# A change to a kernel

A Trainium2 kernel in raw Bass. Each change is traced through the code before it is run; then its result is given, and at the end why.

## The inputs

From the reference program:

~~~python
D_MODEL = 2048
BATCH = 1
SEQ = 512
DEPTH = 2
CHUNK = 64
N_MEM = 256
N_A_LAYERS = DEPTH // 2
N_B_LAYERS = DEPTH - N_A_LAYERS
D_RNN = 3 * D_MODEL // 4
RNN_BLOCK = 128
N_RNN_BLOCKS = D_RNN // RNN_BLOCK
CONV_WIDTH = 4
LRU_C = 8.0
SB_HEAD_DIM = 128
D_SB = 3 * D_MODEL // 4
N_SB_HEADS = D_SB // SB_HEAD_DIM
N_MEM_HEADS = 4
MEM_HEAD_DIM = 128
D_MEM = N_MEM_HEADS * MEM_HEAD_DIM
D_MIX = D_RNN + D_MEM
Q_BLOCK = 128
EPS = 1e-6
kernel_name = "yoco_rglru_stickbreaking_memory_trunk"
_drawn_inputs = setup_inputs
def setup_inputs(seed: int = 0) -> dict:
    key = jax.random.key(seed)
    ks = jax.random.split(key, 24)
    f32 = jnp.float32
    def normal(k, shape, scale):
        return jax.random.normal(k, shape, f32) * scale
    def gain(k, shape):
        return 1.0 + 0.02 * jax.random.normal(k, shape, f32)
    a_pow = jax.random.uniform(ks[13], (N_A_LAYERS, D_RNN), f32, 0.9, 0.999)
    s = a_pow ** (1.0 / LRU_C)
    lru_lambda = jnp.log(s) - jnp.log1p(-s)
    return {
        "x": normal(ks[0], (BATCH, SEQ, D_MODEL), 1.0),
        "mem": normal(ks[1], (BATCH, N_MEM, D_MODEL), 1.0),
        "mem_norm": gain(ks[2], (D_MODEL,)),
        "w_mem_kv": normal(ks[3], (DEPTH, D_MODEL, 2 * D_MEM), D_MODEL ** -0.5),
        "norm_a": gain(ks[4], (N_A_LAYERS, D_MODEL)),
        "w_in_a": normal(ks[5], (N_A_LAYERS, D_MODEL, 2 * D_RNN + 2 * D_MEM), D_MODEL ** -0.5),
        "conv_w": normal(ks[6], (N_A_LAYERS, CONV_WIDTH, D_RNN), CONV_WIDTH ** -0.5),
        "conv_b": normal(ks[7], (N_A_LAYERS, D_RNN), 0.01),
        "w_rec_gate": normal(ks[8], (N_A_LAYERS, N_RNN_BLOCKS, RNN_BLOCK, RNN_BLOCK), RNN_BLOCK ** -0.5),
        "b_rec_gate": normal(ks[9], (N_A_LAYERS, D_RNN), 0.01),
        "w_in_gate": normal(ks[10], (N_A_LAYERS, N_RNN_BLOCKS, RNN_BLOCK, RNN_BLOCK), RNN_BLOCK ** -0.5),
        "b_in_gate": normal(ks[11], (N_A_LAYERS, D_RNN), 0.01),
        "lru_lambda": lru_lambda,
        "w_out_a": normal(ks[12], (N_A_LAYERS, D_MIX, D_MODEL), D_MIX ** -0.5),
        "kv_norm": gain(ks[14], (D_MODEL,)),
        "w_kv": normal(ks[15], (D_MODEL, 2 * D_SB), D_MODEL ** -0.5),
        "norm_b": gain(ks[16], (N_B_LAYERS, D_MODEL)),
        "w_in_b": normal(ks[17], (N_B_LAYERS, D_MODEL, 2 * D_SB + 2 * D_MEM), D_MODEL ** -0.5),
        "w_out_b": normal(ks[18], (N_B_LAYERS, D_SB + D_MEM, D_MODEL), (D_SB + D_MEM) ** -0.5),
        "final_norm": gain(ks[19], (D_MODEL,)),
    }
def setup_inputs(seed=0):
    import zlib
    import numpy as np
    out = dict(_drawn_inputs(seed))
    spreads = {}
    factors = {'mem_norm': 8.0,
     'norm_a': 6.601,
     'b_rec_gate': 8.0,
     'b_in_gate': 8.0,
     'kv_norm': 8.0,
     'norm_b': 8.0,
     'final_norm': 2.916}
    for name, (base, spread) in spreads.items():
        noise = np.random.default_rng([zlib.crc32(name.encode()), seed]).standard_normal(out[name].shape)
        drawn = base * np.exp(spread * noise) if base else spread * noise
        out[name] = __import__('jax').numpy.asarray(drawn.astype(out[name].dtype))
    for name, factor in factors.items():
        out[name] = (out[name] * factor).astype(out[name].dtype)
    return out
~~~

## The kernel

This version passes the check below. Parts that the changes do not touch are left out, as marked.

~~~python
from contextlib import ExitStack
import concourse.bass as bass
from concourse import mybir
P = 128
T = 512
D = 2048
NK = D // P
KS = 4
C = 512
NT = T // P
M = 256
NMB = M // P
# ... lines 13 to 15 left out
MH = 4
EPS = 1e-6
LRU_C = 8.0
SCALE = float(P) ** -0.5
CONV = 4
G_MEM = 0
G_A = 4
G_OUTA = 12
# ... lines 24 to 29 stand in the diff
F32 = mybir.dt.float32
F32R = mybir.dt.float32r
ALU = mybir.AluOpType
ACT = mybir.ActivationFunctionType
AX_X = mybir.AxisListType.X
def in_column(q):
    return (q // 2) * C + (q % 2) * DR if q < 2 * NPAIR else 2 * DR + (q - 2 * NPAIR) * C
class Chain:
    def __init__(self, eng, sem):
        self.eng, self.sem, self.base, self.n = eng, sem, 0, 0
    def mark(self, ins):
        ins.then_inc(self.sem, 1)
        self.n += 1
        return self.base + self.n
    def wait(self, value):
        self.eng.wait_ge(self.sem, value)
    def link(self, ins):
        self.wait(self.mark(ins))
    def enter(self, i, per):
        self.total = self.base + self.n
        self.base, self.n, self.per = self.total + i * per, 0, per
# ... lines 51 to 53 left out
def trunk(nc, x, x_t, mem, mem_t, gain_cols, chan_cols, w_mem_kv, w_in_a, w_rec_gate, w_in_gate,
# ... lines 55 to 57 left out
    x_tv = x_t.rearrange("(c k p) t -> c p k t", k=4, p=P)
    mem_tv = mem_t.rearrange("(c k p) t -> c p k t", k=4, p=P)
    out_v = out.rearrange("b (t p) n -> (b p) t n", p=P)
    wa, woa, wb, wob = w_in_a[0], w_out_a[0], w_in_b[0], w_out_b[0]
    y_dram = nc.dram_tensor("y_scratch", [NK, P, T], F32, kind="Internal").ap()
# ... lines 63 to 68 stand in the diff
            return ctx.enter_context(nc.sbuf_tensor(name, shape, dt))
        def sem(name):
            return ctx.enter_context(nc.semaphore(name))
        act_hi = sb("act_hi", [P, NK, T], F32R)
        act_lo = sb("act_lo", [P, NK, T], F32R)
        w_hi = sb("w_hi", [P, 2, KS, C], F32R)
        w_lo = sb("w_lo", [P, 2, KS, C], F32R)
        w_raw = sb("w_raw", [P, 2, KS, C])
        f_at = nc.sbuf_base
        f_raw = sb("f_raw", [P, 2, 4, C])
        memt_hi = act_hi[:, 8:16, :].rearrange("p a (b m) -> p (a b) m", m=M)
        memt_lo = act_lo[:, 8:16, :].rearrange("p a (b m) -> p (a b) m", m=M)
        km = sb("km", [P, 2, MH, M])
        vm = sb("vm", [P, 2, NMB, MH * P])
        XR = 4 * (T + 4)
# ... lines 84 to 86 left out
        xr = work[:, 0:XR].rearrange("p (b t) -> p b t", b=4)
        def block(n):
            return work[:, XR + 2048 * n:XR + 2048 * (n + 1)]
        def four(n):
            return block(n).rearrange("p (b t) -> p b t", b=4)
        def split_at(name, shape, n, offset=0):
            at = f_at if n is None else work_at + 4 * (XR + 2048 * n)
            return nc.alloc_sbuf_tensor_at(name, shape, F32R, offset=at + 4 * offset)
        xc, ra, ig, th, gg, sg = four(0), four(1), four(2), four(3), four(4), four(5)
        stage = four(7)
# ... lines 97 to 103 left out
        keep, beta = four(0), four(1)
# ... lines 105 to 113 left out
        mv_lo = split_at("mv_lo", [P, 2, NMB, P], 0, 1536)
        pm = work[:, 0:1024].rearrange("p (t m) -> p t m", t=NT)
        pmt_hi = split_at("pmt_hi", [P, NMB, T], 2)
        pmt_lo = split_at("pmt_lo", [P, NMB, T], 2, 1024)
        mo = four(3)
# ... lines 119 to 124 stand in the diff
        m_beta = sb("m_beta", [P, P])
        rstd_bc = sb("rstd_bc", [P, T])
        gains = sb("gains", [P, 64])
        chan = sb("chan", [P, 96])
        x_nat = work[:, XR + 2048:XR + 5 * 2048].rearrange("p (t n) -> p t n", t=NT)
        mem_nat = work[:, XR + 5 * 2048:XR + 7 * 2048].rearrange("p (t n) -> p t n", t=NMB)
        diag = four(7)
# ... lines 132 to 135 left out
        ss = sb("ss", [P, 4, 4])
        ms = sb("ms", [P, 4])
        rms = sb("rms", [P, 4])
        rstd = sb("rstd", [P, 4])
        rstd_m = sb("rstd_m", [P, 4])
        mx = sb("mx", [P, 4])
        nmx = sb("nmx", [P, 4])
        rsum = sb("rsum", [P, 4])
        rinv = sb("rinv", [P, 4])
        main = ctx.enter_context(nc.psum_tensor("main", [P, 4, C], F32))
        aux = ctx.enter_context(nc.psum_tensor("aux", [P, 4, C], F32))
# ... lines 147 to 154 left out
        hi_ready = sem("hi_ready")
        lo_ready = sem("lo_ready")
        slab_done = sem("slab_done")
        bank_done = sem("bank_done")
        bank_free = sem("bank_free")
        fill_tr = sem("fill_tr")
        fill_hi = sem("fill_hi")
        fill_lo = sem("fill_lo")
# ... lines 163 to 167 left out
        ms_ready = sem("ms_ready")
# ... lines 169 to 184 left out
        h_stored = sem("h_stored")
# ... lines 186 to 202 left out
        mkv_lo = sem("mkv_lo")
# ... lines 204 to 209 left out
        xc_high = sem("xc_high")
        xc_low = sem("xc_low")
        mo_done = sem("mo_done")
        mo_read = sem("mo_read")
        h2_loaded = sem("h2_loaded")
# ... lines 215 to 222 stand in the diff
        @blk.sync
        def _(sp):
            def load_slab(G, j, src, rows=None):
                if not (isinstance(G, int) and 4 * G + j < 2):
                    sp.wait_ge(lo_ready, 4 * (4 * G + j - 1))
                sp.dma_start(w_raw[:, j % 2, :, :],
                             src[C * j:C * (j + 1), :].rearrange("(k p) n -> p k n", p=P)
                             ).then_inc(w_loaded[j % 2], 16)
            def load_fill(f, src, width=C):
                if f >= 2:
                    sp.wait_ge(fill_lo, 4 * (f - 1))
                sp.dma_start(f_raw[:, f % 2, :, 0:width], src).then_inc(f_loaded[f % 2], 16)
            def load_in(w, G0):
                def group(G, col):
                    for j in range(4):
                        load_slab(G, j, w[:, bass.ds(col, C)])
                for j in range(4):
                    load_slab(G0, j, w[:, 0:C])
                    if G0 == G_A and j == 0:
                        load_fill(F_X + 3, x_tv[3])
                    if G0 == G_A and j < 2:
                        sp.dma_start(x_nat[:, 2 + j, :], x_v[:, 2 + j, :]).then_inc(nat_loaded[2], 16)
# ... lines 245 to 250 left out
            for k in range(2):
                sp.dma_start(w_raw[:, 0, k, :], w_0[:, k, :]).then_inc(w_first[k], 16)
            sp.dma_start(f_raw[:, 0, 1:4, 0:M], mem_tv[0, :, 1:4, :]).then_inc(f_loaded[0], 16)
            sp.dma_start(w_raw[:, 0, 2:4, :], w_0[:, 2:4, :]).then_inc(w_loaded[0], 16)
            for m in range(4):
                for j in range(4):
# ... lines 257 to 260 left out
                    if m == 0 and j == 1:
                        sp.dma_start(chan[:], chan_cols).then_inc(chan_loaded, 16)
                    if 4 * m + j in (3, 4):
                        t = 4 * m + j - 3
                        sp.dma_start(mem_nat[:, t, :], mem_v[:, t, :]).then_inc(nat_loaded[0], 16)
# ... lines 266 to 269 left out
                    if m == 3 and j in (1, 3):
                        sp.dma_start(x_nat[:, j // 2, :], x_v[:, j // 2, :]).then_inc(nat_loaded[1], 16)
            load_in(wa, G_A)
            def load_out(w, G0, y, f0, ystart):
                for j in range(4):
                    sp.wait_ge(y_stored, ystart + 16 * (j + 1))
                    load_fill(f0 + j, y[4 * j:4 * j + 4].rearrange("k p t -> p k t"))
                    load_slab(G0, j, w[:, 0:C])
            load_out(woa, G_OUTA, y_dram, F_YA, 0)
            with sp.Fori(0, 3) as i:
                for j in range(4):
                    load_slab(i + (G_OUTA + 1), j, woa[:, bass.ds(C * i + C, C)])
            for j in range(4):
                sp.wait_ge(h_stored, 16 * (j + 1))
                load_fill(F_H + j, h_v[:, :, C * j:C * j + C])
                load_slab(G_KV, j, w_kv[:, 0:C])
            with sp.Fori(0, 5) as i:
                for j in range(4):
# ... lines 288 to 296 stand in the diff
                    sp.dma_start(out_v[:, t, 1024 * half:1024 * half + 1024],
                                 h2[:, t, 2 * half:2 * half + 2].rearrange("p c n -> p (c n)")).then_inc(out_stored, 16)
            sp.wait_ge(out_stored, 16 * 2 * NT)
        @blk.gpsimd
        def _(pool):
# ... lines 302 to 305 left out
            nc.gpsimd.memset(xr[:, :, 0:3], 0.0).then_inc(const_step, 1)
            pool.wait_ge(const_step, 5)
            nc.gpsimd.affine_select(out=ident[:], in_=ident[:], compare_op=ALU.not_equal, fill=1.0, base=0,
                                    pattern=[[-1, P]], channel_multiplier=1).then_inc(const_ready, 1)
            nc.gpsimd.affine_select(out=m_keep[:], in_=m_keep[:], compare_op=ALU.is_ge, fill=0.0, base=0,
# ... lines 311 to 320 stand in the diff
                if not (isinstance(G, int) and 4 * G + j < 2):
                    act.wait_ge(slab_done, 4 * G + j - 1)
                act.wait_ge(w_loaded[j % 2], 16 * (2 * G + j // 2 + 1))
                for k in range(KS):
                    s = 1.0 if gain is None else gain[:, KS * j + k:KS * j + k + 1]
                    nc.scalar.activation(w_hi[:, j % 2, k, :], w_raw[:, j % 2, k, :], ACT.Copy, scale=s
                                         ).then_inc(hi_ready, 1)
            def split_next(G, j, gain, next_gain=None):
                if j < 3:
                    split(G, j + 1, gain)
                else:
                    split(G + 1, 0, next_gain)
            def fill(f, c, dst, nt, freed=None):
                act.wait_ge(f_loaded[f % 2], 16 * (f // 2 + 1))
                act.wait_ge(fill_hi, 4 * f)
                for t in range(nt):
                    nc.scalar.activation(junk[:, t, :], f_raw[:, f % 2, t, :], ACT.Square, accum_out=ss[:, t, c:c + 1])
                if freed is not None:
                    act.wait_ge(slab_done, freed)
                for k in range(4):
                    act.wait_ge(fill_tr, 4 * (f - F_H) + k + 1)
                    nc.scalar.activation(dst[:, 4 * c + k, :], aux[:, k, 0:P * nt], ACT.Copy).then_inc(fill_hi, 1)
            def fill_t(f, c, dst, width, freed=None):
                act.wait_ge(f_loaded[f % 2], 16 * (f // 2 + 1))
                if freed is not None:
                    act.wait_ge(slab_done, freed)
                nc.scalar.activation(dst[:, 4 * c:4 * c + 4, :], f_raw[:, f % 2, :, 0:width], ACT.Copy
                                     ).then_inc(fill_hi, 4)
            def squares_of(rows, t):
                for c in range(4):
                    last = nc.scalar.activation(four(0)[:, c, :], rows[:, t, C * c:C * c + C], ACT.Square,
                                                accum_out=ss[:, t, c:c + 1])
                last.then_inc(sumsq_ready, 1)
            def fill_y(f, c, freed):
                act.wait_ge(f_loaded[f % 2], 16 * (f // 2 + 1))
                act.wait_ge(slab_done, freed)
                for k in range(4):
                    nc.scalar.activation(act_hi[:, 4 * c + k, :], f_raw[:, f % 2, k, :], ACT.Copy).then_inc(fill_hi, 1)
# ... lines 359 to 361 left out
            def keys_out(L):
                act.wait_ge(kmt_done, L + 1)
                for n in range(2):
                    last = nc.scalar.activation(km[:, L, 2 * n:2 * n + 2, :],
# ... lines 366 to 407 left out
            def mem_scores(L, n):
                act.wait_ge(nmx_ready, 4 * L + n + 1)
                for t in range(NT):
                    last = nc.scalar.activation(pm[:, t, :], aux[:, t // 2, M * (t % 2):M * (t % 2) + M], ACT.Exp,
# ... lines 412 to 466 left out
            with act.Fori(0, NPAIR) as i:
                for q in range(2):
                    G = 2 * i + (G_A + 1 + q)
                    for j in range(4):
# ... lines 471 to 492 left out
                        if slot == 3:
                            act.wait_ge(gates_read, 4 * i + 4)
                            for b in range(4):
                                nc.scalar.activation(th[:, b, :], ra[:, b, :], ACT.Tanh,
                                                     scale=c_pos[:, bass.ds(4 * i + b, 1)])
                            for b in range(4):
                                nc.scalar.activation(ra[:, b, :], ra[:, b, :], ACT.Exp,
                                                     scale=c_neg[:, bass.ds(4 * i + b, 1)]).then_inc(decay_ready, 1)
# ... lines 501 to 591 left out
            with act.Fori(0, NPAIR) as i:
                for q in range(2):
                    G = 2 * i + (G_B + 1 + q)
                    for j in range(4):
# ... lines 596 to 617 left out
                        if 4 * q + j == 7:
                            store_y(y2_dram, i, i + 5)
# ... lines 620 to 622 left out
            mem_branch(1, G_B + 7, g_b, 8, y2_dram, F_YB)
            def load_h2(c):
                act.dma_start(h2[:, :, c, :], h_v[:, :, C * c:C * c + C]).then_inc(h2_loaded, 16)
            act.wait_ge(y_stored, 128)
            for c in range(4):
                load_h2(c)
            act.dma_start(fgain, final_norm.rearrange("(a n) -> a n", a=1).broadcast_to([P, D])).then_inc(h2_loaded, 16)
            for j in (2, 3):
                split_next(G_OUTB, j, None)
            def squares(c, t):
# ... lines 633 to 660 stand in the diff
            V = nc.vector
            def split(G, j, gain=None, hooks=()):
                for k in range(KS):
                    if k in hooks:
                        hooks[k]()
                    dve.wait_ge(hi_ready, 4 * (4 * G + j) + k + 1)
                    lo, hi = w_lo[:, j % 2, k, :], w_hi[:, j % 2, k, :].bitcast(F32)
                    if gain is None:
                        ins = V.tensor_tensor(lo, w_raw[:, j % 2, k, :], hi, ALU.subtract)
                    else:
                        ins = V.scalar_tensor_tensor(lo, w_raw[:, j % 2, k, :], gain[:, KS * j + k:KS * j + k + 1], hi,
                                                     ALU.mult, ALU.subtract)
                    ins.then_inc(lo_ready, 1)
            def split_next(G, j, gain, next_gain=None, hooks=()):
                if j < 3:
                    split(G, j + 1, gain, hooks)
                else:
                    split(G + 1, 0, next_gain, hooks)
            def fill(f, c, hi, lo, nt):
                for k in range(4):
                    dve.wait_ge(fill_hi, 4 * f + k + 1)
                    V.tensor_tensor(lo[:, 4 * c + k, :], aux[:, k, 0:P * nt], hi[:, 4 * c + k, :].bitcast(F32),
                                    ALU.subtract).then_inc(fill_lo, 1)
            def fill_t(f, c, hi, lo, width):
                dve.wait_ge(fill_hi, 4 * f + 4)
                V.tensor_tensor(lo[:, 4 * c:4 * c + 4, :], f_raw[:, f % 2, :, 0:width],
                                hi[:, 4 * c:4 * c + 4, :].bitcast(F32), ALU.subtract).then_inc(fill_lo, 4)
# ... lines 688 to 690 left out
            def fill_y(f, c):
                for k in range(4):
                    dve.wait_ge(fill_hi, 4 * f + k + 1)
                    V.tensor_tensor(act_lo[:, 4 * c + k, :], f_raw[:, f % 2, k, :],
                                    act_hi[:, 4 * c + k, :].bitcast(F32), ALU.subtract).then_inc(fill_lo, 1)
# ... lines 696 to 728 left out
            def mem_out(m):
                for b in range(NMB):
# ... lines 731 to 734 left out
                    dst = stage[:, b, :] if m % 2 == 0 else vm[:, m // 2, b, :]
# ... lines 736 to 769 left out
            def rstd_rows(n):
                inverse_root(n, rstd)
                for t in range(NT):
                    last = V.tensor_scalar(diag[:, t, 0:P], ident[:], rstd[:, t:t + 1], None, ALU.mult)
# ... lines 774 to 787 left out
            def mem_norm_probs(L, n):
                dve.wait_ge(p_exp, 4 * L + n + 1)
                ch.link(V.reciprocal(rinv[:], rsum[:]))
                for t in range(NT):
                    last = V.tensor_scalar(pm[:, t, :], pm[:, t, :], rinv[:, t:t + 1], None, ALU.mult)
# ... lines 793 to 856 left out
            with dve.Fori(0, NPAIR) as i:
                ch.enter(i, 2 * (2 + 2 * (CONV - 2)) + 2 + 6)
                for q in range(2):
                    G = 2 * i + (G_A + 1 + q)
                    for j in range(4):
                        slot = 4 * q + j
                        split_next(G, j, g_a, g_a)
                        if slot in (0, 1):
# ... lines 865 to 872 left out
                            for tap in range(1, CONV):
                                for b in two:
                                    ch.wait(at[b])
                                    ins = V.scalar_tensor_tensor(xc[:, b, :], xr[:, b, tap:tap + T],
# ... lines 877 to 946 left out
            def kv_out(n, G, keys):
                for b in range(4):
                    bank(G, b)
                    if keys:
                        ins = V.tensor_tensor(stage[:, b, :], main[:, b, :], rstd_bc[:], ALU.mult)
# ... lines 952 to 979 left out
            with dve.Fori(0, NPAIR) as i:
                ch.enter(i, PER_B)
                for q in range(2):
                    G = 2 * i + (G_B + 1 + q)
                    for j in range(4):
                        h, second, slot = (4 * q + j) // 2, j % 2, 4 * q + j
# ... lines 986 to 1016 left out
                        if second:
# ... lines 1018 to 1022 left out
                            elif h == 2:
                                V.tensor_tensor(gg[:, h, :], aux[:, 0, :], gg[:, h, :], ALU.mult)
                            else:
                                V.tensor_tensor(gg[:, h, :], aux[:, 0, :], gg[:, h, :], ALU.mult).then_inc(y_ready, 1)
                        if slot == 3:
                            gate_out(G, 2)
                            gate_out(G, 3)
                        if slot == 7:
# ... lines 1031 to 1037 left out
            mem_branch(1, G_B + 7, g_b, F_YB)
            for j in (2, 3):
                split_next(G_OUTB, j, None)
            dve.wait_ge(h2_loaded, 16 * 5)
            def h2_out(c, t):
                bank(G_OUTB + c, t)
# ... lines 1044 to 1067 stand in the diff
                dve.wait_ge(rms_ready, 4 + t)
                ch.link(V.reciprocal(r, a))
                ch.link(V.scalar_tensor_tensor(a, r, m, r, ALU.mult, ALU.mult))
# ... lines 1071 to 1078 stand in the diff
            def three_passes(o, a, b, first=True, final=True):
                TE.matmul(o, a[0], b[0], start=first, stop=False)
                TE.matmul(o, a[0], b[1], start=False, stop=False)
                return TE.matmul(o, a[1], b[0], start=False, stop=final)
            def slab(G, j, form, hooks=()):
                hooks = dict(hooks)
                p = j % 2
                nt = NMB if form == "M" else 4
                for t in range(nt):
                    if t in hooks:
                        hooks[t]()
                    if form == "M":
                        o = main[:, 2 * (G % 2) + t, :]
                        if j == 0 and G >= 2:
                            pe.wait_ge(bank_free, 2 * G + t - 3)
                    else:
                        o = main[:, t, :]
                        if j == 0:
                            pe.wait_ge(bank_free, 4 * G + t - 11)
                    for k in range(KS):
                        kk = KS * j + k
                        if t == 0:
                            pe.wait_ge(lo_ready, 4 * (4 * G + j) + k + 1)
                        if form == "M" and t == 0 and G == 0 and j == 0:
                            pe.wait_ge(fill_lo, k + 1)
                        w = (w_hi[:, p, k, :], w_lo[:, p, k, :])
                        if form == "M":
                            a, b = (memt_hi[:, kk, P * t:P * t + P], memt_lo[:, kk, P * t:P * t + P]), w
                        elif form == "N":
                            a, b = (act_hi[:, kk, P * t:P * t + P], act_lo[:, kk, P * t:P * t + P]), w
                        else:
                            a, b = [x[:, P * t:P * t + P] for x in w], (act_hi[:, kk, :], act_lo[:, kk, :])
                        last = three_passes(o, a, b, kk == 0, kk == NK - 1)
                    if j == 3 and t < nt - 1:
                        last.then_inc(bank_done, 1)
                last.then_inc(slab_done, 1)
            def transpose_fill(f, nt, before=None):
# ... lines 1116 to 1118 left out
                for k in range(4):
                    for t in range(nt):
                        last = TE.transpose(aux[:, k, P * t:P * t + P], f_raw[:, f % 2, t, P * k:P * k + P], ident[:])
# ... lines 1122 to 1131 left out
            def keys_transposed(L):
# ... lines 1133 to 1135 left out
                for h in range(MH):
                    for b in range(NMB):
                        last = TE.transpose(aux[:, h // 2, M * (h % 2) + P * b:M * (h % 2) + P * b + P],
# ... lines 1139 to 1145 left out
            def rstd_row(n):
                pe.wait_ge(diag_ready, n)
                for t in range(NT):
                    last = TE.matmul(aux[:, 3, P * t:P * t + P], ones[:], diag[:, t, 0:P], start=True, stop=True)
                last.then_inc(bc_done, 1)
            def gates(i, b):
# ... lines 1152 to 1156 left out
                for n in range(2):
                    last = three_passes(aux[:, 2 * (b % 2) + n, :], (gate_hi[:, n, b, :], gate_lo[:, n, b, :]),
                                        (xc_hi[:, b, :], xc_lo[:, b, :]))
                last.then_inc(gates_done, 1)
            def mem_scores(L, n):
# ... lines 1162 to 1168 left out
                for t in range(NT):
                    last = three_passes(aux[:, t // 2, M * (t % 2):M * (t % 2) + M],
# ... lines 1171 to 1173 left out
            def mem_transposed(L, n):
# ... lines 1175 to 1177 left out
                for m in range(NMB):
                    for t in range(NT):
                        last = TE.transpose(aux[:, 2 + m, P * t:P * t + P], pm[:, t, P * m:P * m + P], ident[:])
                last.then_inc(pt_done, 1)
            def mem_values(L, n):
                pe.wait_ge(pt_lo, 2 * (4 * L + n) + 2)
                for m in range(NMB):
                    last = three_passes(aux[:, 2, :], (mv_hi[:, n % 2, m, :], mv_lo[:, n % 2, m, :]),
# ... lines 1186 to 1247 left out
            def stick_transposed(i, h):
                pe.wait_ge(w_ready, 4 * (4 * i + h) + 4)
                for k in range(NT):
                    bank, at = ((1, 0), (2, 0), (3, 0), (2, 384))[k]
                    for t in range(k, NT):
                        o = aux[:, bank, at + P * (t - k):at + P * (t - k) + P]
                        c = T - P * (t + 1) + P * k
                        last = TE.transpose(o, beta[:, t, c:c + P], ident[:])
                last.then_inc(wt_done, 1)
            def stick_values(i, h):
                pe.wait_ge(wt_low, 3 * (4 * i + h) + 3)
                order = [(0, 0), (0, 1), (0, 2), (3, 0), (1, 0), (3, 1), (1, 1), (3, 2), (1, 2), (2, 0), (2, 1), (2, 2)]
                for k, n in order:
                    at = (0, 512, 1024, 896)[k]
                    v = kv[:, h % 2, (2, 2, 3)[n], P * k:P * k + P]
                    w = (wt_hi, wt_lo, wt_hi)[n][:, at:at + T - P * k]
                    last = TE.matmul(aux[:, 0, P * k:T], v, w, start=(k, n) == order[0], stop=(k, n) == order[-1])
                last.then_inc(o_done, 1)
            for j in range(4):
                slab(G_B, j, "T")
            with pe.Fori(0, NPAIR) as i:
                for q in range(2):
                    for j in range(4):
                        h = 2 * q + j // 2
                        if j % 2 == 0:
                            hooks = {(1 if h == 0 else 0): lambda: stick_scores(i, h)}
                        else:
                            late = 1 if h == 0 else 0
# ... lines 1276 to 1296 stand in the diff
    from concourse.bass_utils import run_bass_kernel_spmd
    nc = bacc.Bacc("TRN2", target_bir_lowering=False, num_devices=1, dynamic_dma_scratch_size=1024)
    def columns(v):
        return np.asarray(v).reshape(-1, P).T
# ... lines 1301 to 1311 left out
    for name, v in data.items():
        a = np.ascontiguousarray(v)
        arrays[f"in_{name}"] = a
        args[name] = nc.dram_tensor(f"in_{name}", a.shape, mybir.dt.from_np(a.dtype), kind="ExternalInput").ap()
# ... lines 1316 to 1319 left out
~~~

## The check

Each version is built for the chip and then run in the instruction-level simulator with its race detector on. The run must end, and the outputs must be finite and agree with the reference within bounds. A version can fail by a data race, a semaphore race, a deadlock, NaN or inf, wrong values, a read of memory that it has not written, or a refusal by the build. The simulator fills memory that was never written with NaN and refuses most reads of bytes that still belong to an earlier tile.

## Change 1, to the kernel above

~~~diff
--- before.py
+++ after.py
@@ -24,6 +24,12 @@
 G_KV = 16
 G_B = 22
 G_OUTB = 30
+G_PAIR = G_OUTB + 2
+U_PAIR = 4 * G_PAIR
+N_PAIR = 14
+HALF = T // 2
+KQ = NK // 2
+P_1, P_2, P_5, P_7, P_6, P_3, P_4 = range(7)
 F_MEM, F_X, F_YA, F_H, F_YB = 0, 4, 8, 12, 16
 WT_WIDTH = (512, 512, 256)
 Z_ORDER = ((1, 3, 0), (0, 2, 384), (2, 2, 0), (3, 1, 0))
@@ -63,6 +69,10 @@
     y2_dram = nc.dram_tensor("y2_scratch", [NK, P, T], F32, kind="Internal").ap()
     h_dram = nc.dram_tensor("h_scratch", [T, D], F32, kind="Internal").ap()
     h_v = h_dram.rearrange("(t p) n -> p t n", p=P)
+    wq = {(r, c): wob[KQ * P * r:KQ * P * (r + 1), C * (2 + c):C * (3 + c)] for r in range(2) for c in range(2)}
+    sums_dram = nc.dram_tensor("weight_sums", [4, KQ * P, C], F32, kind="Internal").ap()
+    b11, b12, b21, b22 = wq[0, 0], wq[0, 1], wq[1, 0], wq[1, 1]
+    t1, t2, t3, t4 = (sums_dram[n] for n in range(4))
     kv_dram = nc.dram_tensor("kv_scratch", [NB, P, 4, T], F32, kind="Internal").ap()
     with ExitStack() as ctx:
         def sb(name, shape, dt=F32):
@@ -119,6 +129,16 @@
         junk = four(0)
         h2 = work[:, XR:XR + 4 * 2048].rearrange("p (t c n) -> p t c n", t=NT, c=4)
         fgain = block(4)
+        pair_raw = [w_raw[:, 0], w_raw[:, 1], four(5), four(6)]
+        s1 = block(7)[:, 0:1024].rearrange("p (t n) -> p t n", t=2)
+        s3 = block(7)[:, 1024:2048].rearrange("p (t n) -> p t n", t=2)
+        sq_junk = xr
+        def quad(rows):
+            return rows.rearrange("p (k t) -> p k t", k=KQ)
+        q_a21 = quad(km[:].rearrange("p l h m -> p (l h m)"))
+        q_a12 = quad(vm[:].rearrange("p l b m -> p (l b m)"))
+        q_a22, q_a11 = (quad(f_raw[:, n].rearrange("p b c -> p (b c)")) for n in range(2))
+        s_1, s_3, s_2, s_4 = q_a22, q_a21, q_a11, q_a12
         ident = sb("ident", [P, P])
         ones = sb("ones", [P, P])
         m_keep = sb("m_keep", [P, P])
@@ -215,8 +235,16 @@
         sq_ready = sem("sq_ready")
         scaled = [sem("scaled0"), sem("scaled1")]
         scale_ready = sem("scale_ready")
-        last_gain = sem("last_gain")
-        pregain = sem("pregain")
+        pair_loaded = [sem(f"pair_loaded{n}") for n in range(4)]
+        quad_loaded = [sem(f"quad_loaded{n}") for n in range(4)]
+        sums_made = sem("sums_made")
+        sum_ready = sem("sum_ready")
+        sum_hi = sem("sum_hi")
+        sum_lo = sem("sum_lo")
+        first_tile = sem("first_tile")
+        p1_copied = sem("p1_copied")
+        p5_read = sem("p5_read")
+        quadrant = sem("quadrant")
         out_stored = sem("out_stored")
         dve_chain = sem("dve_chain")
         blk = ctx.enter_context(nc.Block())
@@ -288,9 +316,33 @@
                     load_slab(i + (G_KV + 1), j, w_kv[:, bass.ds(C * i + C, C)])
             load_in(wb, G_B)
             load_out(wob, G_OUTB, y2_dram, F_YB, 64)
-            with sp.Fori(0, 3) as i:
-                for j in range(4):
-                    load_slab(i + (G_OUTB + 1), j, wob[:, bass.ds(C * i + C, C)])
+            def load_quad(n, dst, k0, tok):
+                sp.dma_start(dst, y2_dram[k0:k0 + KQ, :, tok:tok + HALF].rearrange("k p t -> p k t")
+                             ).then_inc(quad_loaded[n], 16)
+            def load_pair(u):
+                w = (b11, b21, t1, t3, t2, b22, t4)[u // 2]
+                if u < 2:
+                    sp.wait_ge(lo_ready, 4 * (U_PAIR + u - 1))
+                if u >= 4:
+                    sp.wait_ge(lo_ready, 4 * (U_PAIR + u - 3))
+                sp.dma_start(pair_raw[u % 4], w[C * (u % 2):C * (u % 2 + 1), :].rearrange("(k p) n -> p k n", p=P)
+                             ).then_inc(pair_loaded[u % 4], 16)
+            for j in range(4):
+                load_slab(G_OUTB + 1, j, wob[:, C:2 * C])
+                if j == 0:
+                    sp.wait_ge(mkv_lo, 2 * MH)
+                    load_quad(0, q_a21, 0, HALF)
+                    sp.wait_ge(fill_lo, 4 * (F_YB + 3))
+                    load_quad(1, q_a22, KQ, HALF)
+                if j == 1:
+                    sp.wait_ge(fill_lo, 4 * (F_YB + 4))
+                    load_quad(2, q_a11, 0, 0)
+                    load_quad(3, q_a12, KQ, 0)
+                if j >= 2:
+                    load_pair(j)
+            sp.wait_ge(sums_made, 16 * 32)
+            for u in (0, 1, *range(4, N_PAIR)):
+                load_pair(u)
             for t in range(NT):
                 for half in range(2):
                     sp.wait_ge(scaled[half], t + 1)
@@ -311,10 +363,24 @@
                                     pattern=[[1, P]], channel_multiplier=-1).then_inc(const_ready, 1)
             nc.gpsimd.affine_select(out=m_beta[:], in_=m_beta[:], compare_op=ALU.is_gt, fill=0.0, base=0,
                                     pattern=[[-1, P]], channel_multiplier=1).then_inc(const_ready, 1)
-            for t in range(NT):
-                pool.wait_ge(sq_ready, 12 + t + 1)
-                nc.gpsimd.tensor_tensor(h2[:, t, 3, :], h2[:, t, 3, :], fgain[:, 3 * C:4 * C], ALU.mult
-                                        ).then_inc(last_gain, 1)
+            def move(dst, src, op):
+                for r in range(4):
+                    rows = slice(2 * P * r, 2 * P * r + 2 * P)
+                    pool.dma_start(dst[rows], src[rows], accum_op=op).then_inc(sums_made, 16)
+            pool.wait_ge(h_stored, 64)
+            move(t1, b11, ALU.bypass)
+            move(t3, b12, ALU.bypass)
+            pool.wait_ge(sums_made, 16 * 8)
+            move(t1, b12, ALU.add)
+            move(t3, b22, ALU.add)
+            pool.wait_ge(sums_made, 16 * 16)
+            move(t2, t1, ALU.bypass)
+            pool.wait_ge(sums_made, 16 * 20)
+            move(t2, b22, ALU.add)
+            pool.wait_ge(sums_made, 16 * 24)
+            move(t4, t2, ALU.bypass)
+            pool.wait_ge(sums_made, 16 * 28)
+            move(t4, b21, ALU.add)
         @blk.scalar
         def _(act):
             def split(G, j, gain=None):
@@ -633,28 +699,85 @@
                 act.wait_ge(bank_free, 4 * (G_OUTB + c) + t - 7)
                 if t == 0 and c:
                     act.wait_ge(sq_ready, 4 * c)
-                nc.scalar.activation(stage[:, t, :], h2[:, t, c, :], ACT.Square, accum_out=ss[:, t, c:c + 1]
+                nc.scalar.activation(sq_junk[:, t, 0:T], h2[:, t, c, :], ACT.Square, accum_out=ss[:, t, c:c + 1]
                                      ).then_inc(sq_ready, 1)
-            for n in range(1, 4):
-                for j in range(4):
-                    if not (n == 3 and j == 3):
-                        split_next(G_OUTB + n, j, None)
-                    if n == 3 and j == 2:
-                        nc.scalar.activation(nmx[:], rms[:], ACT.Sqrt)
-                    if j == 0:
-                        for t in range(NT):
-                            squares(n - 1, t)
+            def pair_split(u):
+                act.wait_ge(slab_done, U_PAIR + u - 1)
+                act.wait_ge(pair_loaded[u % 4], 16 * (u // 4 + 1))
+                for k in (0, 2):
+                    nc.scalar.activation(w_hi[:, u % 2, k:k + 2, :], pair_raw[u % 4][:, k:k + 2, :], ACT.Copy
+                                         ).then_inc(hi_ready, 2)
+            def sum_split(s, k0, tok):
+                for k in (0, 4):
+                    nc.scalar.activation(act_hi[:, k0 + k:k0 + k + 4, tok:tok + HALF], s[:, k:k + 4, :], ACT.Copy
+                                         ).then_inc(sum_hi, 1)
+            def product_copy(i, banks, dst, copied):
+                for t in range(2):
+                    if t == 0:
+                        act.wait_ge(first_tile, i + 1)
+                    else:
+                        act.wait_ge(slab_done, U_PAIR + 2 * i + 2)
+                    nc.scalar.activation(dst[:, t, :], banks[:, t, :], ACT.Copy).then_inc(copied, 1)
+            def quadrant_squares(n, row, col):
+                for t in range(2):
+                    act.wait_ge(quadrant, 2 * n + t + 1)
+                    slot = 2 * (n % 2) + t
+                    act.wait_ge(sq_ready, 8 + 2 * n + t - 3)
+                    at = 3 if n >= 2 else 2
+                    nc.scalar.activation(sq_junk[:, slot, 0:T], h2[:, 2 * row + t, 2 + col, :], ACT.Square,
+                                         accum_out=ss[:, 2 * row + t, at:at + 1]).then_inc(sq_ready, 1)
+            for j in range(4):
+                if j < 3:
+                    split(G_OUTB + 1, j + 1)
+                else:
+                    pair_split(0)
+                    act.wait_ge(sum_ready, 1)
+                    sum_split(s_1, 0, HALF)
+                if j == 0:
+                    for t in range(NT):
+                        squares(0, t)
+            pair_split(1)
             for t in range(NT):
-                squares(3, t)
-                if t == 0:
-                    act.wait_ge(ms_ready, 4)
+                squares(1, t)
+            pair_split(2)
+            product_copy(P_1, aux[:, 0:2, :], s1, p1_copied)
+            pair_split(3)
+            act.wait_ge(sum_ready, 3)
+            sum_split(s_2, 0, 0)
+            pair_split(4)
+            pair_split(5)
+            sum_split(s_3, KQ, 0)
+            pair_split(6)
+            pair_split(7)
+            act.wait_ge(sum_ready, 4)
+            sum_split(s_4, 0, HALF)
+            quadrant_squares(0, 0, 0)
+            pair_split(8)
+            pair_split(9)
+            pair_split(10)
+            pair_split(11)
+            nc.scalar.activation(nmx[:], rms[:], ACT.Sqrt)
+            pair_split(12)
+            quadrant_squares(1, 1, 1)
+            pair_split(13)
+            def row_root(t):
                 act.wait_ge(sq_ready, 12 + t + 1)
                 nc.scalar.activation(rms[:, t:t + 1], ss[:, t, 3:4], ACT.Sqrt, bias=mx[:, t:t + 1], scale=1.0 / D
                                      ).then_inc(rms_ready, 1)
+            def row_scale(t):
                 act.wait_ge(scale_ready, t + 1)
-                act.wait_ge(last_gain, t + 1)
-                o = h2[:, t, 2:4, :]
-                nc.scalar.activation(o, o, ACT.Copy, scale=rstd[:, t:t + 1]).then_inc(scaled[1], 1)
+                o = h2[:, t, 0:2, :]
+                nc.scalar.activation(o, o, ACT.Copy, scale=rstd[:, t:t + 1]).then_inc(scaled[0], 1)
+            quadrant_squares(2, 0, 1)
+            act.wait_ge(ms_ready, 4)
+            for t in (0, 1):
+                row_root(t)
+            for t in (0, 1):
+                row_scale(t)
+            quadrant_squares(3, 1, 0)
+            for t in (2, 3):
+                row_root(t)
+                row_scale(t)
         @blk.vector
         def _(dve):
             ch = Chain(dve, dve_chain)
@@ -1044,24 +1167,101 @@
                 V.tensor_tensor(h2[:, t, c, :], main[:, t, :], h2[:, t, c, :], ALU.add).then_inc(bank_free, 1)
             for t in range(NT):
                 h2_out(0, t)
-            for c in range(1, 4):
-                for j in range(4):
-                    if not (c == 3 and j == 3):
-                        split_next(G_OUTB + c, j, None)
-                    if j == 1:
-                        for t in range(NT):
-                            dve.wait_ge(sq_ready, 4 * (c - 1) + t + 1)
-                            V.tensor_tensor(h2[:, t, c - 1, :], h2[:, t, c - 1, :], fgain[:, C * (c - 1):C * c],
-                                            ALU.mult).then_inc(pregain, 1)
-                if c < 3:
+            def pair_split(u):
+                for k in (0, 2):
+                    dve.wait_ge(hi_ready, 4 * (U_PAIR + u) + k + 2)
+                    V.tensor_tensor(w_lo[:, u % 2, k:k + 2, :], pair_raw[u % 4][:, k:k + 2, :],
+                                    w_hi[:, u % 2, k:k + 2, :].bitcast(F32), ALU.subtract).then_inc(lo_ready, 2)
+            def sum_split(n, s, k0, tok):
+                for k in (0, 4):
+                    dve.wait_ge(sum_hi, 2 * n + k // 4 + 1)
+                    V.tensor_tensor(act_lo[:, k0 + k:k0 + k + 4, tok:tok + HALF], s[:, k:k + 4, :],
+                                    act_hi[:, k0 + k:k0 + k + 4, tok:tok + HALF].bitcast(F32), ALU.subtract
+                                    ).then_inc(sum_lo, 1)
+            def pregain(c, t):
+                V.tensor_tensor(h2[:, t, c, :], h2[:, t, c, :], fgain[:, C * c:C * c + C], ALU.mult)
+            def product_tile(i, t):
+                if t == 0:
+                    dve.wait_ge(first_tile, i + 1)
+                else:
+                    dve.wait_ge(slab_done, U_PAIR + 2 * i + 2)
+            r11, r12, r21, r22 = (h2[:, 2 * r:2 * r + 2, 2 + c, :] for r in range(2) for c in range(2))
+            p_1, p_2, p_5, p_7 = aux[:, 0:2, :], aux[:, 2:4, :], main[:, 0:2, :], main[:, 2:4, :]
+            p_6, p_3, p_4 = p_1, p_2, p_5
+            for j in range(4):
+                if j < 3:
+                    split(G_OUTB + 1, j + 1)
+                else:
+                    pair_split(0)
+                    sum_split(0, s_1, 0, HALF)
+                if j == 0:
+                    dve.wait_ge(quad_loaded[0], 16)
+                    dve.wait_ge(quad_loaded[1], 16)
+                    V.tensor_tensor(s_1, q_a21, q_a22, ALU.subtract).then_inc(sum_ready, 1)
+                if j == 1:
+                    dve.wait_ge(sq_ready, 4)
                     for t in range(NT):
-                        h2_out(c, t)
-            dve.wait_ge(pregain, 12)
+                        pregain(0, t)
+                    dve.wait_ge(quad_loaded[2], 16)
+                    V.tensor_tensor(s_3, q_a11, q_a21, ALU.subtract).then_inc(sum_ready, 1)
+                if j == 2:
+                    dve.wait_ge(sum_ready, 2)
+                    V.tensor_tensor(s_2, s_1, q_a11, ALU.subtract).then_inc(sum_ready, 1)
+                    dve.wait_ge(sum_ready, 3)
+                    dve.wait_ge(quad_loaded[3], 16)
+                    V.tensor_tensor(s_4, q_a12, s_2, ALU.add).then_inc(sum_ready, 1)
+            for t in range(NT):
+                h2_out(1, t)
+            pair_split(1)
+            pair_split(2)
+            dve.wait_ge(sq_ready, 8)
+            pregain(1, 0)
+            pregain(1, 1)
+            pair_split(3)
+            sum_split(1, s_2, 0, 0)
+            pair_split(4)
+            dve.wait_ge(p1_copied, 2)
+            ch.link(V.tensor_tensor(r11, r11, s1, ALU.add))
+            pair_split(5)
+            sum_split(2, s_3, KQ, 0)
+            pair_split(6)
+            for t in range(2):
+                product_tile(P_2, t)
+                V.tensor_tensor(r11[:, t, :], p_2[:, t, :], r11[:, t, :], ALU.add).then_inc(quadrant, 1)
+            pair_split(7)
+            sum_split(3, s_4, 0, HALF)
+            pair_split(8)
+            product_tile(P_5, 1)
+            ch.mark(V.tensor_tensor(r22, p_5, r22, ALU.add))
+            V.tensor_tensor(r12, p_5, r12, ALU.add).then_inc(p5_read, 1)
+            dve.wait_ge(p5_read, 1)
+            pair_split(9)
+            pregain(1, 2)
+            pregain(1, 3)
+            pair_split(10)
+            pair_split(11)
+            product_tile(P_6, 1)
+            ch.link(V.tensor_tensor(s1, p_6, s1, ALU.add))
+            ch.link(V.tensor_tensor(s3, p_7, s1, ALU.add))
+            ch.mark(V.tensor_tensor(r12, r12, s1, ALU.subtract))
+            for t in range(2):
+                V.tensor_tensor(r22[:, t, :], r22[:, t, :], s3[:, t, :], ALU.subtract).then_inc(quadrant, 1)
+            pair_split(12)
+            ch.link(V.tensor_tensor(r21, r21, s3, ALU.add))
+            dve.wait_ge(sq_ready, 10)
+            pregain(2, 0)
+            pregain(2, 1)
+            pair_split(13)
+            for t in range(2):
+                product_tile(P_3, t)
+                V.tensor_tensor(r12[:, t, :], p_3[:, t, :], r12[:, t, :], ALU.add).then_inc(quadrant, 1)
+            dve.wait_ge(sq_ready, 12)
+            pregain(3, 2)
+            ch.mark(V.tensor_tensor(h2[:, 3, 3, :], h2[:, 3, 3, :], fgain[:, 3 * C:4 * C], ALU.mult))
             ch.link(V.reduce_sum(mx[:], ss[:, :, 0:3], AX_X))
             V.tensor_scalar(mx[:], mx[:], 1.0 / D, EPS, ALU.mult, ALU.add).then_inc(ms_ready, 1)
             dve.wait_ge(ms_ready, 4)
-            for t in range(NT):
-                h2_out(3, t)
+            def row_out(t):
                 dve.wait_ge(sq_ready, 12 + t + 1)
                 m, r, a = ms[:, t:t + 1], rstd[:, t:t + 1], rms[:, t:t + 1]
                 V.tensor_scalar(m, ss[:, t, 3:4], 1.0 / D, mx[:, t:t + 1], ALU.mult, ALU.add)
@@ -1071,8 +1271,19 @@
                 ch.link(V.tensor_scalar(a, a, -0.5, 1.5, ALU.mult, ALU.add))
                 V.tensor_tensor(r, r, a, ALU.mult).then_inc(scale_ready, 1)
                 dve.wait_ge(scale_ready, t + 1)
-                o = h2[:, t, 0:2, :]
-                V.tensor_scalar(o, o, rstd[:, t:t + 1], None, ALU.mult).then_inc(scaled[0], 1)
+                last, other = (3, 2) if t < 2 else (2, 3)
+                o = h2[:, t, other, :]
+                V.tensor_scalar(o, o, rstd[:, t:t + 1], None, ALU.mult)
+                o = h2[:, t, last, :]
+                V.scalar_tensor_tensor(o, o, rstd[:, t:t + 1], fgain[:, C * last:C * last + C], ALU.mult, ALU.mult
+                                       ).then_inc(scaled[1], 1)
+            row_out(0)
+            row_out(1)
+            for t in range(2):
+                product_tile(P_4, t)
+                V.tensor_tensor(r21[:, t, :], p_4[:, t, :], r21[:, t, :], ALU.add).then_inc(quadrant, 1)
+            row_out(2)
+            row_out(3)
         @blk.tensor
         def _(pe):
             TE = nc.tensor
@@ -1276,21 +1487,36 @@
                             hooks = {late: lambda: stick_transposed(i, h), late + 2: lambda: stick_values(i, h)}
                         slab(2 * i + (G_B + 1 + q), j, "T", hooks)
             mem_branch(1, G_B + 7, G_OUTB, F_YB)
-            with pe.Fori(0, 2) as i:
-                for j in range(4):
-                    slab(i + (G_OUTB + 1), j, "N")
-            for j in range(2):
-                slab(G_OUTB + 3, j, "N")
-            for t, j in ((0, 2), (1, 2), (0, 3), (1, 3), (2, 2), (2, 3), (3, 2), (3, 3)):
-                for k in range(KS):
-                    kk = KS * j + k
-                    if t == 0:
-                        pe.wait_ge(lo_ready, 4 * (4 * (G_OUTB + 3) + j) + k + 1)
-                    last = three_passes(main[:, t, :], (act_hi[:, kk, P * t:P * t + P], act_lo[:, kk, P * t:P * t + P]),
-                                        (w_hi[:, j % 2, k, :], w_lo[:, j % 2, k, :]), False, kk == NK - 1)
-                if j == 3 and t < 3:
-                    last.then_inc(bank_done, 1)
-            last.then_inc(slab_done, 2)
+            for j in range(4):
+                slab(G_OUTB + 1, j, "N")
+            def product(i, banks, k0, tok, before):
+                for c in range(2):
+                    u = 2 * i + c
+                    for t in range(2):
+                        if c == 0:
+                            before(t)
+                        a = slice(tok + P * t, tok + P * t + P)
+                        for k in range(KS):
+                            kk = k0 + KS * c + k
+                            if t == 0 and k % 2 == 0:
+                                pe.wait_ge(lo_ready, 4 * (U_PAIR + u) + k + 2)
+                            last = three_passes(banks[:, t, :], (act_hi[:, kk, a], act_lo[:, kk, a]),
+                                                (w_hi[:, u % 2, k, :], w_lo[:, u % 2, k, :]),
+                                                c == 0 and k == 0, c == 1 and k == KS - 1)
+                        if c == 1 and t == 0:
+                            last.then_inc(first_tile, 1)
+                    last.then_inc(slab_done, 1)
+            pe.wait_ge(mo_read, 2 * MH)
+            product(P_1, aux[:, 0:2, :], 0, 0, lambda t: None)
+            product(P_2, aux[:, 2:4, :], KQ, 0, lambda t: None)
+            pe.wait_ge(sum_lo, 2)
+            product(P_5, main[:, 0:2, :], 0, HALF, lambda t: pe.wait_ge(bank_free, 4 * G_PAIR + t - 11))
+            pe.wait_ge(sum_lo, 6)
+            product(P_7, main[:, 2:4, :], KQ, 0, lambda t: pe.wait_ge(bank_free, 4 * G_PAIR + t - 9))
+            product(P_6, aux[:, 0:2, :], 0, 0, lambda t: pe.wait_ge(p1_copied, t + 1))
+            pe.wait_ge(sum_lo, 8)
+            product(P_3, aux[:, 2:4, :], 0, HALF, lambda t: pe.wait_ge(quadrant, t + 1))
+            product(P_4, main[:, 0:2, :], KQ, HALF, lambda t: pe.wait_ge(p5_read, 1))
 def kernel(**inputs):
     import concourse.bacc as bacc
     import numpy as np
~~~

### Trace

1. Hunks in order.
- Constants: G_PAIR=32, U_PAIR=128, 14 half-products, and order P_1,P_2,P_5,P_7,P_6,P_3,P_4 = 0..6.
- DRAM: quarters of the right half of `wob`, and `sums_dram`.
- SBUF views: `pair_raw` on `w_raw` and blocks 5 and 6; `s1`, `s3` on block 7; `sq_junk` on `xr`; quads on `km`, `vm`, `f_raw`.
- Semaphores: two removed, with all their waits, and new ones added.
- SP: slabs of group 31, quads, pairs.
- Pool: last-gain multiply removed, DRAM sums added.
- ACT and DVE: new tail.
- PE: group 31, then seven products in aux and main.

2. Is the algebra right? Pool makes t1=b11+b12, t3=b12+b22, t2=t1+b22, t4=t2+b21. DVE makes s_1=a21-a22, s_3=a11-a21, s_2=s_1-a11, s_4=a12+s_2. Let U2=P1+P6 = a21(b11+b12+b22)-a22(b11+b12+b22)-a11(b12+b22), and U3=U2+P7 = a21·b11-a22(b11+b12+b22).
- r11 gets P1+P2.
- r12 gets P5-U2+P3 = a11·b12+a12·b22.
- r22 gets P5-U3 = a21·b12+a22·b22.
- r21 gets U3+P4 = a21·b11+a22·b21.
All four are the wanted blocks. `load_pair` picks `(b11, b21, t1, t3, t2, b22, t4)[u // 2]`, which agrees with the product order.

3. Do the pool sums race? One `move` is 4 DMAs, or 64 counts. The waits are 128, 256, 320, 384 and 448, each the full total issued so far, and SP waits 512. An accumulate beside another access of the same bytes loses data according to the Trainium skill's DMA page; here t1's copy is fully landed before its add, and t2 and t4 likewise. Row chunks are disjoint. Accumulation is issued from GpSimd, as that page requires. Each DMA has 256 rows of 2 KiB, about 16 rows plus a completion per engine. `dynamic_dma_scratch_size=1024` is small; the page warns about the carveout, but gives no figure for this setting. The cutting in four keeps each DMA small. This remains a modest risk.

4. Quads. `km` and `vm` each hold 2048 words = 8×256. `q_a22` is `f_raw[:, 0]`: fill 18 used slot 0, and `fill_lo` ≥ 76 covers fills 0..18. `q_a11` is slot 1: ≥ 80 covers fill 19. y2 is complete, because `load_out` waited `y_stored` up to 128. `km` is guarded by `mkv_lo` ≥ 8; its increments are left out. `vm` is filled later still.

5. In-place sums on DVE. s_1 overwrites a22 after quads 0 and 1. s_3 overwrites a21 later on the same engine, a write after a read, with no wait on s_1 between them. s_2 waits `sum_ready` 2, and s_4 waits 3 and quad 3. ACT splits s_1 after 1, s_2 after 3 and s_4 after 4. `sum_hi` goes in order s_1,s_2,s_3,s_4, and DVE's n=0..3 use the same destinations.

6. May the activations be overwritten? `slab_done` is 128 after group 31.
- s_1 goes over k 0..7, late tokens, after `pair_split(0)` waited 127; slab j=3 reads only kk 12..15.
- s_2 goes over A11 after `pair_split(3)` waited 130, so P1 is done.
- s_3 goes over A12 after 132, so P2 is done.
- s_4 goes over s_1 after 134, so P5 is done.
PE waits `sum_lo` 2, 6 and 8 before P5, P7 and P3; P6's s_2 is the second sum, covered by 6. The low parts follow through `sum_hi`.

7. Weight slots. u uses w_hi[u%2], and the wait 128+u-1 means u-2 is finished, for example u=13 waits 140. Raw slots: u=0 waits `lo_ready` 508 (slab 126, slot 0), u=1 waits 512, and u=4 waits 4·129=516, which is u=0's last. u=2,3 go into blocks 5 and 6 without a new wait; by then SP has seen `y_stored` 128 and `fill_lo` 80, and the visible readers of those blocks precede y. PE waits 4(128+u)+2 and +4, exactly the steps of 2 that DVE makes.

8. PSUM. P1 and P2 in aux wait `mo_read` 8, whose increments are left out. P5 waits `bank_free` 117,118 and P7 119,120: those are h2_out(1,0..3) by the same numbering as `squares`. P6 waits `p1_copied` 1,2; P3 waits `quadrant` 1,2, incremented by the readers of p_2; P4 waits `p5_read`, which sits on the later of two in-order DVE reads. Each tile t has its own bank, so `start` clears only its own bits. The two-bank DVE reads p_5, p_6 and p_7 come after 134, 138 and 138, with PE by then on other banks. Only one PSUM input appears per instruction.

9. DVE dependencies. r11 += s1 is linked. r12's first write is covered by `p5_read`. r22's mark is covered by the next link. s1 and s3 are linked. `r12 - s1` is marked and covered by r21's link, before P3 is added. No stale same-engine read is found.

10. Squares and norms. The junk slot repeats every four; quadrant n,t waits 8+2n+t-3, the square four before. Block 7 no longer serves as junk, so s1 is safe. `quadrant` 1..8 runs r11,r22,r12,r21, matching n=0..3. Column 2 of `ss` comes from r11 and r22, column 3 from the last pair, so the sum over 0:3 at `sq_ready` 12 is complete. Gains: columns 0 and 1 for all rows; column 2 rows 0,1 after 10; column 3 rows 2,3 after 12; the remaining ones in `row_out` with `last` 3 or 2. Each once. Scaling by half: ACT does 0:2 with `scaled[0]`, DVE does 2:4 with `scaled[1]`, as SP expects.

11. Deadlock? SP reaches `sums_made` after issuing slabs and pairs 2,3; Pool depends only on `h_stored`. `load_pair(0)` then feeds ACT, DVE and P1. Middle: ACT pair 8 waits 135, P7's first half; that needs u=6, split by DVE before the r11 tiles are needed elsewhere, and ACT's quadrant_squares(0) needs only P2's tiles. ACT pair 12 waits 139, needing u=10 and `sum_lo` 8, both earlier. End: ACT roots and scales rows 0,1 before quadrant_squares(3), and DVE finishes row_out(0),(1) before P4's tiles. `rms_ready` 4+t follows the three earlier counts. No cycle.

12. Precision: the products keep the three-pass hi/lo form, and the extra sums are fp32 and few, so growth is a small factor.

13. Forecast: a pass is expected. The riskiest new access is PE's P6 and P4 reusing banks that ACT and DVE read, closed by `pe.wait_ge(p1_copied, t + 1)` and `pe.wait_ge(p5_read, 1)`. Leftover doubt lies in the Pool DMA scratch and the unseen `mkv_lo` and `mo_read` increments.

Verdict before the run: it passes the check (chance of passing: 80 in 100).

### Result

The version passed the check. It also gave the right result on a Trainium2 chip.

## Why change 1 passed

A near version was refused by the build:

~~~text
ValueError: This dma_start needs 65 read and 33 write descriptors per DMA engine (16 in use): one per contiguous run of the last dimension (two reads per run, because it accumulates), plus one for the semaphore. On the nc.gpsimd queue each engine's descriptor ring holds 63 (dynamic_dma_scratch_size / 16 - 1). Split it into several dma_starts, or make the runs longer. Too many descriptors (out, then in_) for APs weight_sums and in_w_out_b with shapes [512, 512] and [512, 512]; aps [[512, 512], [1, 512]] and [[2048, 512], [1, 512]]
  line 1548, in kernel: trunk(nc, **args)
  line 354, in trunk: @blk.gpsimd
  line 376, in _: move(t1, b12, ALU.add)
[cut]
~~~

From that version to this one (the hunks that bear on the fault; 12 others are left out):

~~~diff
--- before.py
+++ after.py
@@ -343,5 +341,5 @@
                 if j >= 2:
                     load_pair(j)
-            sp.wait_ge(sums_made, 16 * 16)
+            sp.wait_ge(sums_made, 16 * 32)
             for u in (0, 1, *range(4, N_PAIR)):
                 load_pair(u)
@@ -367,20 +365,20 @@
                                     pattern=[[-1, P]], channel_multiplier=1).then_inc(const_ready, 1)
             def move(dst, src, op):
-                for r in range(2):
-                    rows = slice(C * r, C * r + C)
+                for r in range(4):
+                    rows = slice(2 * P * r, 2 * P * r + 2 * P)
                     pool.dma_start(dst[rows], src[rows], accum_op=op).then_inc(sums_made, 16)
             pool.wait_ge(h_stored, 64)
             move(t1, b11, ALU.bypass)
             move(t3, b12, ALU.bypass)
-            pool.wait_ge(sums_made, 16 * 4)
+            pool.wait_ge(sums_made, 16 * 8)
             move(t1, b12, ALU.add)
             move(t3, b22, ALU.add)
-            pool.wait_ge(sums_made, 16 * 8)
+            pool.wait_ge(sums_made, 16 * 16)
             move(t2, t1, ALU.bypass)
-            pool.wait_ge(sums_made, 16 * 10)
+            pool.wait_ge(sums_made, 16 * 20)
             move(t2, b22, ALU.add)
-            pool.wait_ge(sums_made, 16 * 12)
+            pool.wait_ge(sums_made, 16 * 24)
             move(t4, t2, ALU.bypass)
-            pool.wait_ge(sums_made, 16 * 14)
+            pool.wait_ge(sums_made, 16 * 28)
             move(t4, b21, ALU.add)
         @blk.scalar
~~~

The easiest place to break was the Pool queue's descriptor ring. The kernel sets `dynamic_dma_scratch_size=1024`, and the message gives the ring's limit as 1024 / 16 - 1 = 63 descriptors per engine. It also gives the cost: one descriptor per contiguous run, two reads per run when the DMA accumulates, plus one for the semaphore. This rule comes from the message; the Trainium skill's page on hangs only warns of too many descriptors on the Pool queue.

The near version cut each `move` into two DMAs of `[512, 512]`. The rows of `in_w_out_b` are 2048 apart, so they stay 512 runs, or 32 per engine. The adding DMA `move(t1, b12, ALU.add)` then needs 2·32+1 = 65 reads and 33 writes, and 65 exceeds 63. The two copying moves before it, at 33 by the same rule, were not refused.

Here `for r in range(4)` with `rows = slice(2 * P * r, 2 * P * r + 2 * P)` gives 256 rows, 16 per engine: 33 reads and 17 writes.

Twice the DMAs needs twice the waits. Eight moves of four give 32 increments of 16; Pool's waits rise to `16 * 8`, `16 * 16`, `16 * 20`, `16 * 24`, `16 * 28`, and SP's to `16 * 32`. Each equals everything issued so far. The two versions also differ in 12 hunks that are not printed, and the near version's refusal says nothing about those.

The trace in hindsight. The forecast was right. Step 3 bore on the deciding place: it saw that the cut in four keeps each DMA small and that each wait is the full total, but it had no limit to test against and left a "modest risk".

Step 3 is false where it says "about 16 rows plus a completion per engine" for each DMA: an accumulating one reads twice per run, so it needs 33 read descriptors and 17 writes, against a ring of 63. Step 3 also places the warning about the carveout on the DMA page, but it stands on the page on hangs.

The result settles the scratch doubt. Steps 4 and 8 rested on left-out increments of `mkv_lo` and `mo_read`, and step 11 on those of `rms_ready`; the simulator run with its race detector found nothing there. The algebra of step 2, recounted, holds.

To carry over. When a change adds accumulating DMAs on the Pool queue, count twice the contiguous runs per engine plus one and compare with `dynamic_dma_scratch_size` / 16 - 1; if the DMA is split to fit, recount every wait on its semaphore.
